# A change to a kernel

A Trainium2 kernel in raw Bass. Each change is traced through the code before it is run; then its result is given, and at the end why.

## The inputs

From the reference program:

~~~python
D_MODEL = 1024
BATCH = 1
SEQ = 256
DEPTH = 2
RET_HEADS = 4
RET_QK_DIM = 128
RET_V_DIM = 256
RET_CHUNK = 128
SB_HEADS = 8
SB_HEAD_DIM = 128
SB_BLOCK = 128
D_FF = 4 * D_MODEL
ROPE_BASE = 10000.0
NORM_EPS = 1e-6
GN_EPS = 1e-5
RET_QK = RET_HEADS * RET_QK_DIM
RET_V = RET_HEADS * RET_V_DIM
SB_W = SB_HEADS * SB_HEAD_DIM
IN_SIZES = (RET_QK, RET_QK, RET_V, RET_V, SB_W, SB_W, SB_W, D_MODEL, D_MODEL)
D_IN = RET_QK * 2 + RET_V * 2 + SB_W * 3 + D_MODEL * 2
DEPTH_2 = 1
D_MIX = D_MODEL
POOL_WINDOWS = (2, 4, 8, 16)
POOL_GROUPS = len(POOL_WINDOWS)
POOL_CH = 64
POOL_WIDTH = POOL_GROUPS * POOL_CH
MAX_WIN = max(POOL_WINDOWS)
HGRN_WIDTH = D_MIX - POOL_WIDTH
HGRN_HEAD_DIM = 128
HGRN_HEADS = HGRN_WIDTH // HGRN_HEAD_DIM
CHUNK = 64
D_FF_2 = 4 * D_MODEL
RMS_EPS = 1e-5
IN_WIDTH = POOL_WIDTH + 4 * HGRN_WIDTH
_drawn_inputs = setup_inputs
def setup_inputs(seed=0):
    out = dict(first_inputs(seed))
    for name, value in second_inputs(seed + 1).items():
        if name != "x":
            out[name + "_2"] = value
    return out
def setup_inputs(seed=0):
    import zlib
    import numpy as np
    out = dict(_drawn_inputs(seed))
    spreads = {}
    factors = {'hgrn_norm_g_2': 2.67}
    for name, (base, spread) in spreads.items():
        noise = np.random.default_rng([zlib.crc32(name.encode()), seed]).standard_normal(out[name].shape)
        drawn = base * np.exp(spread * noise) if base else spread * noise
        out[name] = __import__('jax').numpy.asarray(drawn.astype(out[name].dtype))
    for name, factor in factors.items():
        out[name] = (out[name] * factor).astype(out[name].dtype)
    return out
~~~

## The kernel

This version passes the check below. Parts that the changes do not touch are left out, as marked.

~~~python
import math
from contextlib import ExitStack
import numpy as np
import concourse.bass as bass
from concourse import mybir
F32 = mybir.dt.float32
F32R = mybir.dt.float32r
U32 = mybir.dt.uint32
U8 = mybir.dt.uint8
ALU = mybir.AluOpType
ACT = mybir.ActivationFunctionType
P = 128
D = 1024
T = 256
TILES = T // P
KT = D // P
DEPTH = 2
HALF = 512
RET_H, SB_H, HG_H = 4, 8, 6
CAUSAL = T + P
SB_SCALE = P ** -0.5
CHUNK = 64
LEVELS = (64, 32, 16, 8, 4, 2, 1)
WINDOWS = (2, 4, 8, 16)
PAD = 16
GATE_FLOOR = -40.0
NORM_EPS, RMS_EPS, GN_EPS = 1e-6, 1e-5, 1e-5
SLOTS = 4
# ... lines 29 to 35 left out
class Place:
    def __init__(self, fixed, *terms):
        self.fixed, self.terms = fixed, terms
    def __add__(self, n):
        return Place(self.fixed + n, *self.terms)
    def slot(self, n):
        assert all(stride % n == 0 for _, stride in self.terms)
        return self.fixed % n
    def count(self, more=0, per=1):
        v = self.fixed // per + more
        for reg, stride in self.terms:
            v = reg * (stride // per) + v
        return v
def constants():
# ... lines 50 to 61 left out
    before = (s < t).astype(f)
# ... lines 63 to 80 left out
def build(nc, x, w_in, p_ret, p_sb, w_out, w_up, w_down, g_mix, g_mlp, g_final, norm_mix_g_2, w_in_2, pool_w_2,
# ... lines 82 to 84 left out
    with ctx:
# ... lines 86 to 107 left out
        carry = place("carry", [P, 2, 2, T], F32)
# ... lines 109 to 132 left out
        sbqk = place("sbqk", [P, SB_H // 2, 4, T], F32)
# ... lines 134 to 136 left out
        retqkv = place("retqkv", [P, RET_H, 4, T], F32)
        retT = place("retT", [P, RET_H * 2, 2 * T], F32R, ret_at)
        u_at = at[0]
        gr = place("gr", [P, KT, T], F32)
        squares_at = at[0]
        gates = place("gates", [P, 2, KT, T], F32)
# ... lines 143 to 153 left out
        gtmp = place("gtmp", [P, 2, T], F32)
# ... lines 155 to 157 left out
        us = place("us", [P, 2, T], F32, y_at)
# ... lines 159 to 165 left out
        yT = place("yT", [P, KT, 2 * T], F32R, at[0])
        hz = place("hz", [P, HG_H, T], F32)
# ... lines 168 to 170 left out
        hq = place("hq", [P, HG_H, T], F32)
        hg = place("hg", [P, HG_H, T], F32)
# ... lines 173 to 178 left out
        pads = place("pads", [P, 5, 2, PAD + T], F32)
# ... lines 180 to 182 left out
        ps = ctx.enter_context(nc.psum_tensor("ps", [P, 8, HALF], F32))
        def sem(name):
            return ctx.enter_context(nc.semaphore(name))
        raw_in = [sem(f"raw_in{i}") for i in range(SLOTS)]
        hi_ready = sem("hi_ready")
# ... lines 188 to 194 stand in the diff
        ident_in = sem("ident_in")
        gain_in = [sem("gain_in0"), sem("gain_in1")]
        small_set = sem("small_set")
        x_ready = sem("x_ready")
        sq_ready = sem("sq_ready")
        wide_ready, wide_sq_ready, wide_step = (sem(n) for n in ("wide_ready", "wide_sq_ready", "wide_step"))
        mean_ready = sem("mean_ready")
        rstd_ready = sem("rstd_ready")
        h_ready = sem("h_ready")
        h_hi, h_lo, row_sq, row_mean, row_ready = (sem(n) for n in ("h_hi", "h_lo", "row_sq", "row_mean", "row_ready"))
        h_turned = sem("h_turned")
        out_full = sem("out_full")
        down_full = sem("down_full")
        z_full, z_scaled, z_abs, sb_exp, softplus, log_beta, neg_log_rest, masked_rest = (
            sem(n) for n in ("z_full", "z_scaled", "z_abs", "sb_exp", "softplus", "log_beta", "neg_log_rest",
                             "masked_rest"))
        after_full, log_weight, weight_exp, weight_ready, sb_out, sb_hi, sb_lo = (
            sem(n) for n in ("after_full", "log_weight", "weight_exp", "weight_ready", "sb_out", "sb_hi", "sb_lo"))
        ret_summed, square_rounded = sem("ret_summed"), sem("square_rounded")
        rest_rounded, rest_split = sem("rest_rounded"), sem("rest_split")
        turned, rope_cos, rope_sin, rope_done = (sem(n) for n in ("turned", "rope_cos", "rope_sin", "rope_done"))
        ret_scores, ret_decayed, ret_out, ret_copied, ret_mean, ret_centred, ret_squared, ret_var = (
            sem(n) for n in ("ret_scores", "ret_decayed", "ret_out", "ret_copied", "ret_mean", "ret_centred",
                             "ret_squared", "ret_var"))
        ret_log, ret_rstd, ret_normed, ret_gated, ret_hi, ret_lo = (
            sem(n) for n in ("ret_log", "ret_rstd", "ret_normed", "ret_gated", "ret_hi", "ret_lo"))
# ... lines 221 to 290 left out
        def _(sp):
# ... lines 292 to 305 left out
            def mlp_loads(piece, up, down):
# ... lines 307 to 311 left out
                with sp.Fori(0, (FF_PAIRS - 2) // 2) as i:
                    here = Place(piece.fixed + 3, *piece.terms, (i, 4))
# ... lines 314 to 352 left out
            for g in range(len(WINDOWS)):
                lo = 64 * (g % 2)
# ... lines 355 to 378 left out
        def _(pe):
            def mm(o, lhsT, rhs, start, stop):
                return pe.matmul(o, lhsT, rhs, start=start, stop=stop)
            def split_ready(piece):
                pe.wait_ge(lo_ready, piece.count(1))
                s = piece.slot(SLOTS)
                return w_hi[:, s, :], w_lo[:, s, :]
            def across(piece, use, moving, between=None):
                hi, lo = split_ready(piece)
                pe.wait_ge(pair_free, use.count(1))
                for m in range(2):
# ... lines 390 to 397 stand in the diff
            def three(o, stationary, t, hi, lo, start, stop):
                a, b = stationary[:, t * P:(t + 1) * P], stationary[:, T + t * P:T + (t + 1) * P]
                mm(o, a, hi, start, False)
                mm(o, a, lo, False, False)
                return mm(o, b, hi, False, stop)
            def norm(n, piece, use, order):
                by_tile = order is BY_TILE
                def turn_quarter(j):
                    t, c = order[j]
                    pe.wait_ge(h_ready, n.count(0) * 4 + (8 + j + 1))
                    for k in range(4):
                        last = pe.transpose(ps[:, norm_bank(use, j), k * P:(k + 1) * P],
                                            htok[:, t, c * HALF + k * P:c * HALF + (k + 1) * P], ident)
                    last.then_inc(h_turned, 1)
                def products(m, g):
                    bank = ps[:, 2 * use.slot(2) + m, :].rearrange("p (s t) -> p s t", s=2)
                    tokens = slice(g * P, (g + 1) * P) if by_tile else slice(0, T)
                    for k in range(KT) if by_tile else range(4 * g, 4 * g + 4):
                        c = k * 256 + m * P
                        both = hT[:, k, :].rearrange("p (s t) -> p s t", s=2)
                        mm(bank[:, :, tokens], hi[:, c:c + P], both[:, :, tokens], k == 0, False)
                        last = mm(bank[:, 1, tokens], lo[:, c:c + P], both[:, 0, tokens], False, k == KT - 1)
                    return last
                pe.wait_ge(pair_free, use.count(2))
                turn_quarter(0)
                turn_quarter(1)
                hi, lo = split_ready(piece)
# ... lines 425 to 432 left out
            def down(piece, i, first, last_one, slot):
                hi, lo = split_ready(piece)
                pe.wait_ge(u_lo, i.count(1))
                for t, c in BY_TILE:
                    for k in range(2):
                        w = slice(k * D + c * HALF, k * D + (c + 1) * HALF)
                        last = three(ps[:, 4 + 2 * t + c, :], uT[:, slot, k, :], t, hi[:, w], lo[:, w],
# ... lines 440 to 443 left out
            def mlp(n, stage, piece, use):
# ... lines 445 to 447 left out
                with pe.Fori(0, (FF_PAIRS - 2) // 2) as i:
                    here = Place(piece.fixed + 3, *piece.terms, (i, 4))
# ... lines 450 to 454 left out
            def out_piece(piece, i, moving=hT):
                hi, lo = split_ready(piece)
                for t in range(TILES):
                    for k in range(4):
                        w = slice(k * HALF, (k + 1) * HALF)
                        last = three(ps[:, 4 + 2 * t + i % 2, :], moving[:, 4 * (i // 2) + k, :], t, hi[:, w], lo[:, w],
# ... lines 461 to 468 left out
            with pe.Fori(0, DEPTH) as L:
                norm(Place(0, (L, 2)), Place(0, (L, LAYER_PIECES)), Place(0, (L, LAYER_USES)), BY_TILE)
                def stage(name, i):
                    pair, head = Place(i, (L, SB_H // 2)), Place(i, (L, RET_H))
                    if name == "sb_scores":
                        pe.wait_ge(pair_free, use_of("sbk", 3, L).count(3))
                        for j in range(2):
                            q, k = sbqk[:, i, j, :], sbqk[:, i, 2 + j, :]
                            last = causal(ps[:, 4 + j, :], k[:, 0:P], k[:, P:T], q)
                        last.then_inc(z_full, 1)
                    elif name == "sb_after":
                        pe.wait_ge(rest_split, pair.count(1))
                        pe.wait_ge(square_rounded, Place(0, (L, 1)).count(1))
                        for j in range(2):
                            bank = ps[:, 6 + j, :]
                            hi, lo = rest_hi[:, j, :], rest_lo[:, j, :]
# ... lines 485 to 489 left out
                            last = mm(bank[:, T:CAUSAL], later, lo[:, T:CAUSAL], False, True)
                        last.then_inc(after_full, 1)
                    elif name == "sb_out":
                        pe.wait_ge(weight_ready, pair.count(1))
                        pe.wait_ge(pair_free, use_of("sbv", 2 * (i // 2), L).count(3))
                        for j in range(2):
# ... lines 496 to 498 left out
                            last = mm(o[:, P:T], sbv[:, 1, c:c + P], wts[:, j, T:CAUSAL], False, True)
                        last.then_inc(sb_out, 1)
                    elif name == "rotate":
# ... lines 502 to 505 left out
                        for j in range(2):
                            last = mm(ps[:, 4 + j, :], turn, retqkv[:, 2 * j:2 * j + 2, i, :], True, True)
# ... lines 508 to 514 left out
                    elif name == "ret_out":
                        pe.wait_ge(ret_decayed, head.count(1))
                        pe.wait_ge(pair_free, use_of("rv", 2 * (i // 2), L).count(3))
                        for e in range(2):
                            o = ps[:, 5, e * T:(e + 1) * T]
                            mm(o, retqkv[:, i, 2, e * P:(e + 1) * P], rs[:, 0:T], True, False)
                            last = mm(o[:, P:T], retqkv[:, i, 3, e * P:(e + 1) * P], rs[:, T:CAUSAL], False, True)
# ... lines 522 to 530 left out
                for k in range(MIX_PIECES):
# ... lines 532 to 534 left out
                    if kind in ("sbv", "rv"):
                        hi, lo = split_ready(piece)
                        if i % 2 == 0:
                            pe.wait_ge(pair_free, use.count(1))
                        for t in range(TILES):
                            for kk in range(4):
                                w = slice(kk * HALF, (kk + 1) * HALF)
                                last = three(ps[:, 2 * use.slot(2) + t, :], hT[:, 4 * (i % 2) + kk, :], t, hi[:, w],
# ... lines 543 to 562 left out
            def pairs(n):
# ... lines 564 to 567 left out
                if kind == "diag":
                    for j in range(6):
                        h, t = divmod(6 * i + j, 2)
                        c = slice(t * P, (t + 1) * P)
                        last = mm(o[:, j * P:(j + 1) * P], hk[:, h, c], hq[:, h, c], True, True)
                elif kind == "level":
# ... lines 574 to 577 left out
                    for j in range(HG_H * TILES):
# ... lines 579 to 581 left out
                        last = mm(o[:, j * CHUNK:(j + 1) * CHUNK].rearrange("p (b m) -> p b m", m=m),
                                  side if m > 1 else hk[:, j // 2, tokens], rhs, True, True)
                else:
# ... lines 585 to 587 left out
                    for h in range(HG_H):
                        last = mm(o[:, h * P:(h + 1) * P], side[:, h, 0:P], side[:, h, P:T], True, True)
                last.then_inc(pairs_full, 1)
            def slot(n):
                if n == UNIT_SLOT:
                    pe.wait_ge(f_k, 3)
                    pe.wait_ge(silu_done, 3)
                    pairs(0)
                    pairs(1)
                if 0 <= n - UNIT_SLOT < UNITS:
                    pairs(2 + n - UNIT_SLOT)
                if n == OUT_SLOT:
                    pe.wait_ge(pairs_placed, len(PAIRS))
                    for r in range(3):
                        for j in range(2):
                            h = 2 * r + j
                            o, c = ps[:, 4 + r, j * T:(j + 1) * T], slice(h * P, (h + 1) * P)
                            mm(o[:, 0:P], hv[:, 0, c], st[:, 2 * h, :], True, True)
                            mm(o[:, P:T], hv[:, 0, c], cross[:, h, :], True, False)
                            last = mm(o[:, P:T], hv[:, 1, c], st[:, 2 * h + 1, :], False, True)
                        last.then_inc(o_full, 1)
                if n == OUT_SLOT + 1:
                    pe.wait_ge(pool_step, 9)
                    pe.wait_ge(pool_w_in, 16 * len(WINDOWS))
                    for b in range(2):
                        last = mm(ps[:, 7, b * T:(b + 1) * T], pool_w[:, b, :], pmix[:, b, :], True, True)
                    last.then_inc(pool_full, 1)
                    for r in range(3):
                        pe.wait_ge(o_copied, r + 1)
                        pe.wait_ge(o_squared, r + 1)
                        mm(ps[:, 4 + r, :], mean_w, hb[:, 2 * r:2 * r + 2, :], True, True).then_inc(o_mean, 1)
            for k in range(MIX2_PIECES):
                kind, i = mixer2_piece(k)
                piece, use = Place(first + k), Place(use0 + k)
                if kind == "v":
                    hi, lo = split_ready(piece)
                    pe.wait_ge(pair_free, use.count(1))
                    for t in range(TILES):
                        if t == 1:
                            slot(2 * k)
                        for kk in range(KT):
                            w = slice(kk * 256, (kk + 1) * 256)
                            last = three(ps[:, 2 * use.slot(2) + t, 0:256], hT[:, kk, :], t, hi[:, w], lo[:, w],
                                         kk == 0, kk == KT - 1)
                    last.then_inc(piece_used, 1)
                elif kind == "wout":
                    pe.wait_ge(y_lo, 3 if i < 2 else 5)
                    out_piece(piece, i, yT)
                elif k:
                    across(piece, use, hT, lambda: slot(2 * k))
                slot(2 * k + 1)
            mlp(Place(5), ((1, DEPTH * FF_PAIRS),), Place(first + MIX2_PIECES), Place(use0 + MIX2_USES))
        @block.scalar
        def _(act):
            def convert(piece):
                s = piece.slot(SLOTS)
# ... lines 644 to 653 stand in the diff
                    half = slice(c * HALF, (c + 1) * HALF)
                    act.activation(htok[:, t, half], xs[:, t, half], ACT.Square, scale=D ** -0.5,
                                   accum_out=sumsq[:, 2 * t + c:2 * t + c + 1]).then_inc(sq_ready, 1)
            def turned_hi(h, use, order):
                for j, (t, c) in enumerate(order):
                    act.wait_ge(h_turned, h.count(0) * 4 + (j + 1))
                    act.activation(hT[:, 4 * c:4 * c + 4, t * P:(t + 1) * P],
                                   ps[:, norm_bank(use, j), :].rearrange("p (k c) -> p k c", c=P),
                                   ACT.Copy).then_inc(h_hi, 1)
            def mlp(n, h, stage, piece, use, more):
                turned_hi(h, use, BY_HALF)
                for t in range(TILES):
                    act.wait_ge(x_ready, n.count(1) * 4)
                    act.activation(squares[:, :], xs[:, t, :], ACT.Square, scale=D ** -0.5,
# ... lines 668 to 688 stand in the diff
                square_sums(n + 1)
            act.preload_act_table_set("natural_log_exp_and_others")
            act.wait_ge(small_set, 6)
# ... lines 692 to 694 left out
            with act.Fori(0, DEPTH) as L:
                convert(Place(2, (L, LAYER_PIECES)))
                turned_hi(Place(0, (L, 2)), Place(0, (L, LAYER_USES)), BY_TILE)
                def stage(name, i):
                    pair, head = Place(i, (L, SB_H // 2)), Place(i, (L, RET_H))
                    if name == "sb_scores":
                        act.wait_ge(z_full, pair.count(1))
                        act.activation(zs[:, :, :], ps[:, 4:6, 0:CAUSAL], ACT.Copy, scale=SB_SCALE).then_inc(z_scaled, 1)
# ... lines 703 to 709 left out
                    elif name == "sb_out":
                        act.wait_ge(sb_out, pair.count(1))
                        act.activation(sbT[:, 2 * i:2 * i + 2, 0:T],
                                       ps[:, 6, :].rearrange("p (j t) -> p j t", j=2), ACT.Copy).then_inc(sb_hi, 1)
                    elif name == "ret_out":
                        act.wait_ge(ret_out, head.count(1))
                        act.activation(ry[:, i % 2, :, :], ps[:, 5, :].rearrange("p (e t) -> p e t", e=2),
                                       ACT.Copy).then_inc(ret_copied, 1)
# ... lines 718 to 725 left out
                for k in range(MIX_PIECES):
# ... lines 727 to 729 left out
                    if kind in ("sbv", "rv"):
                        if i % 2 == 1:
                            act.wait_ge(piece_used, piece.count(SLOTS + 1))
# ... lines 733 to 744 stand in the diff
                        act.wait_ge(gate_clamped, gate.count(1))
                        act.activation(gtmp[:, :, :], gtmp[:, :, :], ACT.Exp, scale=-1.0).then_inc(gate_exp, 1)
                        act.wait_ge(gate_exp, gate.count(1))
                        act.activation(gtmp[:, :, :], gtmp[:, :, :], ACT.Ln, bias=1.0).then_inc(gate_soft, 1)
                        act.wait_ge(gate_max, gate.count(1))
                        o = gtmp[:, :, :] if kind == "rg" else gates[:, kind == "gb", 2 * i:2 * i + 2, :]
                        act.activation(o, gtmp[:, :, :], ACT.Exp, scale=-1.0).then_inc(gate_sig, 1)
# ... lines 752 to 763 left out
            for t in range(TILES):
                act.wait_ge(rstd_ready, 2 * 2 + (t + 1))
                act.activation(xs[:, t, :], wide[:, t, :], ACT.Copy, scale=rstd[:, t:t + 1]).then_inc(x_ready, 2)
            act.wait_ge(lb_step, 1)
            act.activation(hcol[:, LB_EXP, :], hcol[:, LB_EXP, :], ACT.Exp).then_inc(lb_step, 1)
            def exponents(n):
                side = (hz, hlog)[n % 2]
# ... lines 771 to 787 left out
            for k in range(MIX2_PIECES):
                kind, i = mixer2_piece(k)
                piece, use = Place(first + k), Place(use0 + k)
# ... lines 791 to 799 stand in the diff
                if k in (FIRST_UNITS - 2, FIRST_UNITS - 1):
                    exponents(k - (FIRST_UNITS - 2))
                if beside and beside[0] + 2 < UNITS:
                    exponents(beside[0] + 2)
# ... lines 804 to 808 left out
                h2 = slice(2 * i, 2 * i + 2)
# ... lines 810 to 815 left out
                if kind == "f":
                    act.wait_ge(f_clamped, i + 1)
                    act.activation(hfloor[:, h2, :], hfloor[:, h2, :], ACT.Exp, scale=-1.0).then_inc(f_ez, 1)
                    act.wait_ge(f_ez, i + 1)
                    act.activation(hlog[:, h2, :], hfloor[:, h2, :], ACT.Ln, bias=1.0).then_inc(f_soft, 1)
# ... lines 821 to 823 left out
                if beside and beside[1] + 2 < UNITS:
                    exponents(beside[1] + 2)
# ... lines 826 to 853 left out
        def _(pool):
# ... lines 855 to 969 left out
            for k in range(MIX2_PIECES):
# ... lines 971 to 979 left out
                if k == LAST_UNITS:
# ... lines 981 to 984 left out
                    for j, w in enumerate((1, 2, 4, 8)):
                        b = slice(0 if j < 2 else 1, 2)
                        pool.tensor_tensor(pads[:, j + 1, b, PAD:], pads[:, j, b, PAD:], pads[:, j, b, PAD - w:PAD + T - w],
                                           ALU.add).then_inc(pool_step, 1)
# ... lines 989 to 993 left out
                if kind == "g":
                    pool.wait_ge(silu_sig, 4 + i)
                    v = hg[:, 2 * i:2 * i + 2, :]
# ... lines 997 to 1003 left out
        def _(dve):
            def convert(piece):
                s = piece.slot(SLOTS)
                for n, half in enumerate(HALVES):
                    dve.wait_ge(hi_ready, piece.count(0) * 2 + (n + 1))
                    last = dve.tensor_tensor(w_lo[:, s, half], raw[:, s, half], w_hi[:, s, half].bitcast(F32),
                                             ALU.subtract)
# ... lines 1011 to 1018 stand in the diff
                return slice(c * HALF, (c + 1) * HALF)
            def norm_rows(n, m, t):
                dve.wait_ge(rstd_ready, m.count(0) * 2 + (t + 1))
                dve.wait_ge(gain_in[n.slot(2)], n.count(1, 2) * 16)
                for c in range(2):
                    q = quarter(t, c)
                    dve.scalar_tensor_tensor(out=htok[:, t, q], in0=xs[:, t, q], scalar=rstd[:, t:t + 1],
                                             in1=gain[:, n.slot(2), q], op0=ALU.mult, op1=ALU.mult).then_inc(h_ready, 1)
# ... lines 1027 to 1037 left out
            def out_sums(h, j, piece):
                if j % 2 == 0:
                    dve.wait_ge(out_full, h.count(0, 2) * 2 + (j // 2 + 1))
                else:
                    dve.wait_ge(piece_used, (piece + (j // 2 - 1)).count(SLOTS + 1))
            def down_sums(h, j, piece):
                if j < 3:
                    dve.wait_ge(down_full, h.count(0, 2) * 3 + (j + 1))
                else:
                    dve.wait_ge(piece_used, piece.count(SLOTS + 1))
            def mlp(n, h, stage, piece, use, more):
                for j, (t, c) in enumerate(BY_HALF):
                    q = quarter(t, c)
                    out_sums(h, j, piece + -1)
                    dve.tensor_tensor(xs[:, t, q], ps[:, 4 + 2 * t + c, :], xs[:, t, q], ALU.add).then_inc(x_ready, 1)
                    dve.wait_ge(x_ready, n.count(0) * 4 + (j + 1))
                    dve.wait_ge(gain_in[n.slot(2)], n.count(1, 2) * 16)
                    dve.tensor_tensor(htok[:, t, q], xs[:, t, q], gain[:, n.slot(2), q], ALU.mult).then_inc(h_ready, 1)
                    for q in {2: (0, 1), 3: (2, 3)}.get(j, ()):
                        turned_lo(h, use, q, *BY_HALF[q])
# ... lines 1058 to 1067 stand in the diff
                    if ahead:
                        convert(piece + 3)
                    dve.wait_ge(u_squared, i.count(1))
                    dve.tensor_copy(uT[:, slot, :, 0:T], usq[:, :, :]).then_inc(u_hi, 1)
                    dve.wait_ge(u_hi, i.count(1))
                    split_lo(uT[:, slot, :, T:2 * T], uT[:, slot, :, 0:T], usq[:, :, :]).then_inc(u_lo, 1)
                count = lambda i, *more: Place(i, *((reg, stride * FF_PAIRS) for reg, stride in stage.terms), *more) \
                    + stage.fixed * FF_PAIRS
                up(piece, use, count(0), 0, before=False)
# ... lines 1077 to 1079 left out
                with dve.Fori(0, steps) as i:
                    here, u = Place(piece.fixed + 3, *piece.terms, (i, 4)), Place(use.fixed + 2, *use.terms, (i, 2))
                    for j in range(2):
                        up(here + 2 * j, u + j, count(2 + j, (i, 2)), j)
                        convert(here + (2 * j + 4))
                here, u = piece + (3 + 4 * steps), use + (2 + 2 * steps)
                up(here, u, count(2 + 2 * steps), 0)
                convert(here + 4)
                up(here + 2, u + 1, count(3 + 2 * steps), 1, ahead=more)
                if more:
                    convert(here + 6)
# ... lines 1091 to 1098 left out
            with dve.Fori(0, DEPTH) as L:
                norm(Place(0, (L, 2)), Place(0, (L, LAYER_PIECES)), Place(0, (L, LAYER_USES)),
                     lambda t: norm_rows(Place(0, (L, 2)), Place(0, (L, 1)), t))
                def stage(name, i):
# ... lines 1103 to 1125 left out
                    elif name == "rotate":
# ... lines 1127 to 1130 left out
                        v, tmp = retqkv[:, :, i, :], ry[:, :, :, :].rearrange("p a e t -> p (a e) t")
# ... lines 1132 to 1135 left out
                        dve.tensor_tensor(v, v, tmp, ALU.add).then_inc(rope_done, 1)
# ... lines 1137 to 1143 left out
                    elif name == "ret_var":
# ... lines 1145 to 1149 left out
                        dve.tensor_tensor(y, y, gr[:, 2 * i:2 * i + 2, :], ALU.mult).then_inc(ret_gated, 1)
# ... lines 1151 to 1154 left out
                for k in range(MIX_PIECES):
                    kind, i = mixer_piece(k)
                    piece = Place(k, (L, LAYER_PIECES))
# ... lines 1158 to 1164 stand in the diff
                            else:
# ... lines 1166 to 1180 stand in the diff
                        elif kind == "psb" or i == 0:
# ... lines 1182 to 1188 stand in the diff
                        if kind == "psb":
                            dve.tensor_tensor(gates[:, 1, rows, :], gates[:, 1, rows, :], gtmp[:, :, :],
                                              ALU.mult).then_inc(branch_b, 1)
                        else:
                            dve.tensor_tensor(gtmp[:, :, :], gates[:, 0, rows, :], gtmp[:, :, :],
                                              ALU.mult).then_inc(branch_a, 1)
                            dve.wait_ge(branch_a, part.count(1))
                            dve.tensor_tensor(gtmp[:, :, :], gates[:, 1, rows, :], gtmp[:, :, :],
                                              ALU.add).then_inc(merged, 1)
                            dve.wait_ge(merged, part.count(1))
                            dve.tensor_copy(hT[:, rows, 0:T], gtmp[:, :, :]).then_inc(merged_hi, 1)
                            dve.wait_ge(merged_hi, part.count(1))
                            split_lo(hT[:, rows, T:2 * T], hT[:, rows, 0:T], gtmp[:, :, :]).then_inc(merged_lo, 1)
                    gate = {"ga": 0, "rg": 4, "gb": 8}.get(kind)
                    if gate is not None:
                        gate = Place(gate + i, (L, 12))
                        g = gr[:, 2 * i:2 * i + 2, :] if kind == "rg" else gates[:, kind == "gb", 2 * i:2 * i + 2, :]
                        dve.wait_ge(pair_free, use.count(3))
                        if gate.fixed:
                            dve.wait_ge(gate_sig, gate.count(0))
                        if kind == "rg" and i or kind == "gb" and i == 0:
                            dve.wait_ge(gate_done, Place(i if kind == "rg" else RET_H, (L, RET_H)).count(0))
                        dve.tensor_scalar(gtmp[:, :, :], g, GATE_FLOOR, None, ALU.max).then_inc(gate_clamped, 1)
                    convert(piece + AHEAD)
                    if gate is not None:
                        dve.wait_ge(gate_soft, gate.count(1))
                        dve.scalar_tensor_tensor(out=gtmp[:, :, :], in0=g, scalar=-1.0, in1=gtmp[:, :, :],
# ... lines 1216 to 1260 left out
            def second_side(n):
# ... lines 1262 to 1265 left out
                v = (hz, hlog)[n % 2][:, :, :].rearrange("p h (b two m) -> p (h b) two m", two=2, m=m)[:, :, 1, :]
                q = hq[:, :, :].rearrange("p h (b two m) -> p (h b) two m", two=2, m=m)[:, :, 1, :]
                dve.tensor_tensor(v, v, q, ALU.mult).then_inc(x_second, 1)
            def put(n):
# ... lines 1270 to 1275 left out
                else:
# ... lines 1277 to 1279 left out
                        dve.wait_ge(cols_in, 64)
                    mask = levels_c[:, i, :].bitcast(U32).rearrange("p (b m) -> p b m", m=m)
                    dve.copy_predicated(
# ... lines 1283 to 1289 stand in the diff
                    put(2 + u)
            for k in range(MIX2_PIECES):
                kind, i = mixer2_piece(k)
# ... lines 1293 to 1307 stand in the diff
                    put(0)
                    put(1)
                if kind in ("q", "g"):
                    v = (hq if kind == "q" else hg)[:, h2, :]
                    dve.wait_ge(pair_free, use.count(3))
# ... lines 1313 to 1317 left out
                        dve.wait_ge(silu_done, n)
                    dve.tensor_scalar(htmp[:, :, :], v, GATE_FLOOR, None, ALU.max).then_inc(silu_clamped, 1)
                if kind == "f":
# ... lines 1321 to 1327 stand in the diff
                if 1 <= k <= 3:
                    last2 = slice(2 * k - 2, 2 * k)
                    lg, fl = hlog[:, last2, :], hfloor[:, last2, :]
# ... lines 1331 to 1334 left out
                    dve.tensor_tensor_scan(out=hb[:, last2, :].rearrange("p h t -> p (h t)"), data0=restart_c[:, :],
                                           data1=lg.rearrange("p h t -> p (h t)"), initial=0.0, op0=ALU.mult,
                                           op1=ALU.add).then_inc(f_cum, 1)
                if kind == "f":
                    z, lg, fl = hz[:, h2, :], hlog[:, h2, :], hfloor[:, h2, :]
# ... lines 1340 to 1344 left out
                    dve.tensor_tensor(fl, fl, hcol[:, LB, h2].unsqueeze(2).to_broadcast([P, 2, T]),
# ... lines 1346 to 1349 left out
                    dve.tensor_tensor(hk[:, h2, :], lg, z, ALU.add).then_inc(f_kexp_in, 1)
# ... lines 1351 to 1356 left out
                        dve.tensor_tensor(v, v, htmp[:, :, :], ALU.mult).then_inc(silu_done, 1)
                if k in (FIRST_UNITS - 3, FIRST_UNITS - 2):
                    second_gaps(k - (FIRST_UNITS - 3))
# ... lines 1360 to 1366 stand in the diff
                    dve.wait_ge(pool_step, 4)
                    for g in range(len(WINDOWS)):
                        rows = slice(64 * (g % 2), 64 * (g % 2) + 64)
                        dve.tensor_tensor(pmix[rows, g // 2, :], pads[rows, g + 1, g // 2, PAD:],
                                          counts_c[rows, g // 2, :], ALU.mult).then_inc(pool_step, 1)
                    dve.wait_ge(pool_step, 8)
                    dve.tensor_tensor(pmix[:, :, :], pmix[:, :, :], pads[:, 0, :, PAD:],
# ... lines 1374 to 1416 left out
~~~

## The check

Each version is built for the chip and then run in the instruction-level simulator with its race detector on. The run must end, and the outputs must be finite and agree with the reference within bounds. A version can fail by a data race, a semaphore race, a deadlock, NaN or inf, wrong values, a read of memory that it has not written, or a refusal by the build. The simulator fills memory that was never written with NaN and refuses most reads of bytes that still belong to an earlier tile.

## Change 1, to the kernel above

~~~diff
--- before.py
+++ after.py
@@ -188,7 +188,7 @@
         lo_ready = sem("lo_ready")
         column_free = sem("column_free")
         piece_used = sem("piece_used")
-        pair_act = sem("pair_act")
+        cross_copied, half_copied = sem("cross_copied"), sem("half_copied")
         pair_free = sem("pair_free")
         consts_in = sem("consts_in")
         x_in = [sem("x_in0"), sem("x_in1")]
@@ -390,8 +390,9 @@
                     bank = ps[:, 2 * use.slot(2) + m, :]
                     for k in range(KT):
                         c = k * 256 + m * P
-                        mm(bank, hi[:, c:c + P], moving[:, k, :], k == 0, False)
-                        last = mm(bank[:, T:2 * T], lo[:, c:c + P], moving[:, k, 0:T], False, k == KT - 1)
+                        mm(bank[:, 0:T], hi[:, c:c + P], moving[:, k, 0:T], k == 0, False)
+                        mm(bank[:, 0:T], hi[:, c:c + P], moving[:, k, T:2 * T], False, False)
+                        last = mm(bank[:, 0:T], lo[:, c:c + P], moving[:, k, 0:T], False, k == KT - 1)
                     if m == 0 and between:
                         between()
                 last.then_inc(piece_used, 1)
@@ -644,10 +645,10 @@
                 act.wait_ge(raw_in[s], piece.count(1, SLOTS) * 16)
                 for half in HALVES:
                     act.activation(w_hi[:, s, half], raw[:, s, half], ACT.Copy).then_inc(hi_ready, 1)
-            def carry_cross(piece, use):
+            def carry_cross(h, piece, use):
                 act.wait_ge(piece_used, piece.count(SLOTS + 1))
                 b = 2 * use.slot(2)
-                act.activation(carry[:, use.slot(2), :, :], ps[:, b:b + 2, T:2 * T], ACT.Copy).then_inc(pair_act, 1)
+                act.activation(carry[:, use.slot(2), :, :], ps[:, b:b + 2, T:2 * T], ACT.Copy).then_inc(cross_copied, 1)
             def square_sums(n):
                 for j, (t, c) in enumerate(BY_TILE):
                     act.wait_ge(x_ready, n.count(0) * 4 + (j + 1))
@@ -668,21 +669,18 @@
                                    accum_out=row_sumsq[:, t:t + 1]).then_inc(row_sq, 1)
                     if t == 0:
                         act.wait_ge(row_sq, stage.count(0) * 2 + 1)
-                carry_cross(piece, use)
+                carry_cross(h, piece, use)
                 convert(piece + 3)
-                carry_cross(piece + 1, use + 1)
                 convert(piece + 4)
                 convert(piece + 5)
                 steps = (FF_PAIRS - 2) // 2 - 1
                 with act.Fori(0, steps) as i:
                     here, u = Place(piece.fixed + 3, *piece.terms, (i, 4)), Place(use.fixed + 2, *use.terms, (i, 2))
                     for j in range(2):
-                        carry_cross(here + 2 * j, u + j)
                         convert(here + (2 * j + 3))
                         convert(here + (2 * j + 4))
                 here, u = piece + (3 + 4 * steps), use + (2 + 2 * steps)
                 for j in range(2):
-                    carry_cross(here + 2 * j, u + j)
                     for ahead in (3, 4):
                         if more or 3 + 4 * steps + 2 * j + ahead < MLP_PIECES:
                             convert(here + (2 * j + ahead))
@@ -733,12 +731,12 @@
                             b = ps[:, 2 * use.slot(2), :]
                             if kind == "sbv":
                                 act.activation(sbv[:, 0, HALF * (i // 2):HALF * (i // 2 + 1)], b,
-                                               ACT.Copy).then_inc(pair_act, 1)
+                                               ACT.Copy).then_inc(half_copied, 1)
                             else:
                                 act.activation(retqkv[:, 2 * (i // 2):2 * (i // 2) + 2, 2, :],
-                                               b.rearrange("p (h c) -> p h c", h=2), ACT.Copy).then_inc(pair_act, 1)
-                    elif kind != "wout":
-                        carry_cross(piece, use)
+                                               b.rearrange("p (h c) -> p h c", h=2), ACT.Copy).then_inc(half_copied, 1)
+                    elif not k:
+                        carry_cross(Place(0, (L, 2)), piece, use)
                     convert(piece + AHEAD)
                     gate = Place({"ga": 0, "rg": 4, "gb": 8}.get(kind, 0) + i, (L, 12))
                     if kind in ("rg", "ga", "gb"):
@@ -791,9 +789,9 @@
                 if kind == "v":
                     act.wait_ge(piece_used, piece.count(SLOTS + 1))
                     act.activation(hv[:, 0, 256 * i:256 * (i + 1)], ps[:, 2 * use.slot(2), 0:256],
-                                   ACT.Copy).then_inc(pair_act, 1)
-                elif kind != "wout":
-                    carry_cross(piece, use)
+                                   ACT.Copy).then_inc(half_copied, 1)
+                elif not k:
+                    carry_cross(Place(4), piece, use)
                 n = i + (3 if kind == "g" else 0)
                 convert(piece + AHEAD)
                 beside = units_beside(k)
@@ -1011,8 +1009,12 @@
                 last.then_inc(lo_ready, 1)
             def split_lo(o, hi, value):
                 return dve.tensor_tensor(o, value, hi.bitcast(F32), ALU.subtract)
-            def add_cross(use, o):
-                dve.wait_ge(pair_act, use.count(1))
+            def take(piece, use, o):
+                dve.wait_ge(piece_used, piece.count(SLOTS + 1))
+                b = 2 * use.slot(2)
+                dve.tensor_copy(o, ps[:, b:b + 2, 0:T]).then_inc(pair_free, 1)
+            def add_cross(h, use, o):
+                dve.wait_ge(cross_copied, h.count(1))
                 b = 2 * use.slot(2)
                 dve.tensor_tensor(o, ps[:, b:b + 2, 0:T], carry[:, use.slot(2), :, :], ALU.add).then_inc(pair_free, 1)
             def quarter(t, c):
@@ -1058,10 +1060,10 @@
                 def up(piece, use, i, slot, before=True, ahead=True):
                     if before:
                         dve.wait_ge(u_lo, i.count(0))
-                    dve.wait_ge(pair_act, use.count(1))
-                    b = 2 * use.slot(2)
-                    dve.tensor_tensor(us[:, :, :], ps[:, b:b + 2, 0:T], carry[:, use.slot(2), :, :],
-                                      ALU.add).then_inc(pair_free, 1)
+                    if before:
+                        take(piece, use, us[:, :, :])
+                    else:
+                        add_cross(h, use, us[:, :, :])
                     dve.wait_ge(pair_free, use.count(3))
                     dve.scalar_tensor_tensor(out=usq[:, :, :], in0=us[:, :, :], scalar=0.0, in1=us[:, :, :],
                                              op0=ALU.max, op1=ALU.mult).then_inc(u_squared, 1)
@@ -1158,7 +1160,7 @@
                     use = Place(mixer_use(k), (L, LAYER_USES))
                     if kind in ("sbv", "rv"):
                         if i % 2 == 1:
-                            dve.wait_ge(pair_act, use.count(1))
+                            dve.wait_ge(half_copied, Place(i // 2 + (2 if kind == "rv" else 0), (L, 4)).count(1))
                             b = ps[:, 2 * use.slot(2) + 1, :]
                             if kind == "sbv":
                                 dve.tensor_copy(sbv[:, 1, HALF * (i // 2):HALF * (i // 2 + 1)], b).then_inc(pair_free, 1)
@@ -1166,15 +1168,19 @@
                                 dve.tensor_copy(retqkv[:, 2 * (i // 2):2 * (i // 2) + 2, 3, :],
                                                 b.rearrange("p (h c) -> p h c", h=2)).then_inc(pair_free, 1)
                     elif kind == "sbq":
-                        add_cross(use, sbqk[:, i, 0:2, :])
+                        take(piece, use, sbqk[:, i, 0:2, :])
                     elif kind == "sbk":
-                        add_cross(use, sbqk[:, i, 2:4, :])
+                        take(piece, use, sbqk[:, i, 2:4, :])
                     elif kind in ("rq", "rk"):
-                        add_cross(use, retqkv[:, 2 * i:2 * i + 2, kind == "rk", :])
+                        take(piece, use, retqkv[:, 2 * i:2 * i + 2, kind == "rk", :])
                     elif kind == "rg":
-                        add_cross(use, gr[:, 2 * i:2 * i + 2, :])
+                        take(piece, use, gr[:, 2 * i:2 * i + 2, :])
                     elif kind in ("ga", "gb"):
-                        add_cross(use, gates[:, kind == "gb", 2 * i:2 * i + 2, :])
+                        o = gates[:, kind == "gb", 2 * i:2 * i + 2, :]
+                        if k:
+                            take(piece, use, o)
+                        else:
+                            add_cross(Place(0, (L, 2)), use, o)
                     elif kind in ("psb", "pret"):
                         if kind == "psb" and i == 0:
                             dve.wait_ge(gate_sig, Place(11, (L, 12)).count(1))
@@ -1182,7 +1188,7 @@
                             dve.wait_ge(branch_b, Place((i - 1) % 4, (L, 4)).count(1))
                         else:
                             dve.wait_ge(merged_lo, Place(i - 1, (L, 4)).count(1))
-                        add_cross(use, gtmp[:, :, :])
+                        take(piece, use, gtmp[:, :, :])
                         rows = slice(2 * i, 2 * i + 2)
                         part = Place(i, (L, 4))
                         dve.wait_ge(pair_free, use.count(3))
@@ -1283,7 +1289,7 @@
                         out=st[:, :, :].rearrange("p j (b two m) -> p j b two m", two=2, m=m)[:, :, :, 1, :],
                         mask=mask.unsqueeze(1).to_broadcast([P, HG_H * TILES, CHUNK // m, m]),
                         data=o.rearrange("p (j b m) -> p j b m", b=CHUNK // m, m=m)).then_inc(pairs_placed, 1)
-            def take(u):
+            def unit(u):
                 if u + 1 < UNITS:
                     second_side(u + 1)
                 if u < len(LEVELS):
@@ -1293,15 +1299,18 @@
                 piece, use = Place(first + k), Place(use0 + k)
                 h2 = slice(2 * i, 2 * i + 2)
                 if kind == "v":
-                    dve.wait_ge(pair_act, use.count(1))
+                    dve.wait_ge(half_copied, 8 + i + 1)
                     dve.tensor_copy(hv[:, 1, 256 * i:256 * (i + 1)],
                                     ps[:, 2 * use.slot(2) + 1, 0:256]).then_inc(pair_free, 1)
                 elif kind == "f":
-                    add_cross(use, hz[:, h2, :])
+                    if k:
+                        take(piece, use, hz[:, h2, :])
+                    else:
+                        add_cross(Place(4), use, hz[:, h2, :])
                 elif kind == "pool":
-                    add_cross(use, pads[:, 0, :, PAD:])
+                    take(piece, use, pads[:, 0, :, PAD:])
                 elif kind in ("q", "g"):
-                    add_cross(use, (hq if kind == "q" else hg)[:, h2, :])
+                    take(piece, use, (hq if kind == "q" else hg)[:, h2, :])
                 n = i + (3 if kind == "g" else 0)
                 beside = units_beside(k)
                 if k == FIRST_UNITS:
@@ -1321,7 +1330,7 @@
                     dve.wait_ge(pair_free, use.count(3))
                     dve.tensor_scalar(hfloor[:, h2, :], hz[:, h2, :], GATE_FLOOR, None, ALU.max).then_inc(f_clamped, 1)
                 if beside:
-                    take(beside[0])
+                    unit(beside[0])
                 convert(piece + AHEAD)
                 if beside and beside[0] + 2 < UNITS:
                     second_gaps(beside[0] + 2)
@@ -1360,7 +1369,7 @@
                 if k == FIRST_UNITS - 1:
                     second_side(0)
                 if beside:
-                    take(beside[1])
+                    unit(beside[1])
                     if beside[1] + 2 < UNITS:
                         second_gaps(beside[1] + 2)
                 if k == LAST_UNITS:
~~~

### Trace

1. Hunks in order.
   - Semaphores: `pair_act` becomes `cross_copied` and `half_copied`.
   - PE `across`: three products per k, all into `bank[:, 0:T]`.
   - ACT `carry_cross`: gains `h`, increments `cross_copied`.
   - ACT `mlp`: one `carry_cross` stays; those for piece+1, the loop and the tail go.
   - ACT mixer: sbv/rv copies increment `half_copied`; `carry_cross` only at k = 0. ACT mixer 2 likewise.
   - DVE: new `take(piece, use, o)` waits `piece_used` and copies columns 0:T of two banks; `add_cross` waits `cross_copied`.
   - DVE `up`: `take` if `before`, else `add_cross`.
   - DVE mixer and mixer 2: matching switches, `half_copied` waits; old `take(u)` renamed `unit`.

2. `across` arithmetic. For k = 0: `mm(bank[:, 0:T], hi, moving[:, k, 0:T], k == 0, False)` starts the group, then hi times the low half, then lo times the high half. Formerly hi·low and lo·high went to T:2T and were added later. For k = 7, the lo product carries stop. All 24 products name the same 256 fp32 columns, 1 KiB of one bank. Does the single start suffice? The Trainium skill's PSUM page says a first matmul clears the whole bank's bits over the written quadrants and overwrites its output, and later matmuls add where the bits are set. The output covers all 128 partitions and columns 0:256, so the sum is the full one. Columns T:2T are left stale; whether anyone reads them is step 3.

3. Who still reads T:2T? As the separate cross-term half, only `carry_cross`. It must run exactly for pieces made by `norm`, which still splits its bank in two. PE's `norm` is the first piece of each layer, each MLP and mixer 2; in mixer 2 PE runs `across` under `elif k:`. ACT keeps the call in `mlp` for `piece`, at `elif not k` in both mixers. DVE uses `add_cross` for ga at k = 0, f at k = 0, and `up(..., before=False)`. `k = 0` of mixer 1 must be of kind ga/gb for this pairing; gate index `"ga": 0` and `if gate.fixed:` (no earlier gate) fit ga 0 at the front. The order function itself is left out.

4. Does the second MLP unit reach `take`? Its call sits in lines left out. The default is `before=True`, and uT slot 1 with the single us buffer fits that default; the first call alone shows `before=False`. Nothing printed contradicts it.

5. `cross_copied` counts. Mixer layer L passes `Place(0, (L, 2))`: waits 1 and 3. MLP passes its own h, the same that `turned_hi` multiplies by 4, so 1 and 3 as indices: waits 2 and 4. Mixer 2 `Place(4)`: wait 5; the last MLP, 6. ACT increments once for each in that order: 1, 2, 3, 4, 5, 6. Every count meets its own copy.

6. `half_copied` counts. sbv at i = 1, 3 gives 0+1, 1+1; rv at i = 1, 3 gives 3, 4; layer 1 adds 4: 5 to 8. Mixer 2 v: `8 + i + 1`, 9, 10, 11, hv being 768 wide in pieces of 256. ACT adds one per odd sbv/rv piece: four per layer. The formula needs the sbv pairs before the rv pairs in `mixer_piece`. That order is left out; were rv earlier, its wait for 3 would stall. No printed line shows such an order.

7. `take` waits `piece.count(SLOTS + 1)`: the expression `carry_cross` used for the same piece. Pieces: in the loop `up(here + 2 * j, u + j, ...)`, here = piece+3+4i, equal to the deleted ACT calls `carry_cross(here + 2 * j, u + j)`. First trip: pieces +3, +5 with uses +2, +3; last, the tail's `here`, `here + 2`. PE increments `piece_used` on the last matmul of m = 1, and the Trainium skill's tensor page says matmuls complete in order, so both banks are complete.

8. PSUM reuse. PE waits `pair_free` at `use.count(1)`, i.e. the use two back has been released; `take` increments `pair_free` after its copy. The increment count per use stays one, so `count(3)` waits after it are unchanged. ACT no longer reads those banks for such pieces. For sbv, rv and v, DVE still releases only after `half_copied`, hence after ACT's read of the other bank. No bank is shared unsynchronised.

9. Removed ACT waits on `piece_used`: do they expose w_hi? ACT `convert` waits only `raw_in[s]`, then overwrites slot s, last used four pieces earlier. In the earlier code ACT already converts through all wout pieces with no wait on `piece_used`, and the waits' offset of SLOTS implies a credit of four for a consumer waiting at plain `count(1)`, which fits the loader. The loader's lines are left out. Under that reading, raw_in for piece p+4 follows piece p's use, and p's `lo_ready` precedes that use, so raw and w_lo are covered too.

10. DVE formerly inherited ACT's progress through `pair_act`. Which writes relied on it? gtmp: psb i = 0 waits `gate_sig` 12; later ones wait `branch_b` or `merged_lo`; gate clamps after ga 0 wait `gate_sig`. gates shares bytes with ACT's squares, but ga 0 still goes through `add_cross`, whose `cross_copied` follows squares on ACT's FIFO. us: first through `add_cross`, later after `u_lo`. hz, hq, hg: first f piece carries the order; ACT's silu works on htmp, guarded by `silu_sig`. Destinations sbqk, retqkv and gr are read by PE, DVE or GpSimd, with PE's `piece_used` behind PE's earlier reads.

11. ACT may now run slightly ahead. Could `exponents` or stage writes reach a buffer DVE still reads? Visible ACT stages wait on their own producers: `z_full`, `sb_out`, `ret_out`, `gate_clamped`, `f_clamped`. The body of `exponents` is left out, so its waits cannot be confirmed. carry slot reuse: ACT's next carry follows `norm`'s `pair_free` at `use.count(2)`, which follows DVE's earlier read.

12. Names and legality: the old `take(u)` is renamed at both calls, so no shadowing. `tensor_copy` from one PSUM tensor into fp32 SBUF is legal on Vector, and 0:T of two banks gives [P, 2, T], equal to each destination. `h` exists in `up` from `mlp`.

13. Weighing: no printed line yields a fault. The riskiest new access is `take` reading banks directly, closed by `piece_used` on the last matmul and `pair_free` after the copy. Remaining exposure is in hidden ordering: the mixer order and waits within `exponents`. The forecast is a pass.

Verdict before the run: it passes the check (chance of passing: 79 in 100).

### Result

The version passed the check. It also gave the right result on a Trainium2 chip.

## Why change 1 passed

A near version failed with a semaphore race:

~~~text
SemaphoreRace: Activation (I-5302) increments semaphore 108:pair_act from 37 to 38 and is not ordered after DVE (I-7001)'s wait for it >= 37, which can be met by Activation (I-5295) (incremented it to 37) and also by this update: on hardware the wait may pass after either.
~~~

From that version to this one (the hunks that bear on the fault; 10 others are left out):

~~~diff
--- before.py
+++ after.py
@@ -189,5 +189,5 @@
         column_free = sem("column_free")
         piece_used = sem("piece_used")
-        pair_act = sem("pair_act")
+        cross_copied, half_copied = sem("cross_copied"), sem("half_copied")
         pair_free = sem("pair_free")
         consts_in = sem("consts_in")
@@ -646,11 +646,8 @@
                 for half in HALVES:
                     act.activation(w_hi[:, s, half], raw[:, s, half], ACT.Copy).then_inc(hi_ready, 1)
-            def product_whole(piece):
-                act.wait_ge(piece_used, piece.count(SLOTS + 1))
-                act.sem_inc(pair_act, 1)
-            def carry_cross(piece, use):
+            def carry_cross(h, piece, use):
                 act.wait_ge(piece_used, piece.count(SLOTS + 1))
                 b = 2 * use.slot(2)
-                act.activation(carry[:, use.slot(2), :, :], ps[:, b:b + 2, T:2 * T], ACT.Copy).then_inc(pair_act, 1)
+                act.activation(carry[:, use.slot(2), :, :], ps[:, b:b + 2, T:2 * T], ACT.Copy).then_inc(cross_copied, 1)
             def square_sums(n):
                 for j, (t, c) in enumerate(BY_TILE):
@@ -673,7 +670,6 @@
                     if t == 0:
                         act.wait_ge(row_sq, stage.count(0) * 2 + 1)
-                carry_cross(piece, use)
+                carry_cross(h, piece, use)
                 convert(piece + 3)
-                product_whole(piece + 1)
                 convert(piece + 4)
                 convert(piece + 5)
@@ -1020,10 +1010,11 @@
             def split_lo(o, hi, value):
                 return dve.tensor_tensor(o, value, hi.bitcast(F32), ALU.subtract)
-            def add_cross(use, o, joined=True):
-                dve.wait_ge(pair_act, use.count(1))
+            def take(piece, use, o):
+                dve.wait_ge(piece_used, piece.count(SLOTS + 1))
                 b = 2 * use.slot(2)
-                if joined:
-                    dve.tensor_copy(o, ps[:, b:b + 2, 0:T]).then_inc(pair_free, 1)
-                    return
+                dve.tensor_copy(o, ps[:, b:b + 2, 0:T]).then_inc(pair_free, 1)
+            def add_cross(h, use, o):
+                dve.wait_ge(cross_copied, h.count(1))
+                b = 2 * use.slot(2)
                 dve.tensor_tensor(o, ps[:, b:b + 2, 0:T], carry[:, use.slot(2), :, :], ALU.add).then_inc(pair_free, 1)
             def quarter(t, c):
@@ -1070,11 +1061,8 @@
                     if before:
                         dve.wait_ge(u_lo, i.count(0))
-                    dve.wait_ge(pair_act, use.count(1))
-                    b = 2 * use.slot(2)
                     if before:
-                        dve.tensor_copy(us[:, :, :], ps[:, b:b + 2, 0:T]).then_inc(pair_free, 1)
+                        take(piece, use, us[:, :, :])
                     else:
-                        dve.tensor_tensor(us[:, :, :], ps[:, b:b + 2, 0:T], carry[:, use.slot(2), :, :],
-                                          ALU.add).then_inc(pair_free, 1)
+                        add_cross(h, use, us[:, :, :])
                     dve.wait_ge(pair_free, use.count(3))
                     dve.scalar_tensor_tensor(out=usq[:, :, :], in0=us[:, :, :], scalar=0.0, in1=us[:, :, :],
~~~

The place most easily broken is the hand-over of a plain product from PE to DVE once ACT no longer copies half of it. It holds because `take` waits on `piece_used`, incremented by the last matmul of `across`, and matmuls complete in program order (a skill page). The cross terms sum into `bank[:, 0:T]` under one start. Where ACT still copies, `cross_copied` and `half_copied` are raised only by activations, on a strict FIFO queue.

The near version kept one counter, `pair_act`, and raised it for plain products with `act.sem_inc(pair_act, 1)` in `product_whole`, while `carry_cross` raised it on an activation. The PSUM page decides this: a sequencer-only increment is no completion signal for its engine's earlier instructions that the engine has neither waited for nor drained, since it waits only for their dispatch. The message says the wait for 37 can be met by I-5295 or by I-5302.

The mixer's pairs add up to 36 uses (ga, rg, gb, sbq, sbk, psb, pret 4 each; rq, rk, sbv, rv 2 each). So increment 37 is likely the first MLP `carry_cross`, and 38 `product_whole(piece + 1)`. DVE could then read `carry` before it is written. In the original kernel every `pair_act` increment rode on an activation.

The trace in hindsight. Steps 5 to 7 decided it: each wait is counted against its producer, `cross_copied` 1 to 6 and `half_copied` 1 to 11, and `take` rests on in-order matmuls. The counts recompute. The trace did not ask whether the ACT increments could land out of order, the fault of the near version. Steps 3, 4, 6, 9 and 11 lean on left-out lines: the piece order, the call of the second unit, the loader and `exponents`. The pass settles these for the simulator, and the stated chip result agrees with the output there.

To carry over. When a counting semaphore loses some of its engine-attached increments, check that every remaining increment is ordered after the earlier increments, or after the waits that count only the earlier ones. A bare sequencer increment mixed into the same counter can overtake an earlier activation.
